# A token network with hybrid, sparse-attention and context-merging gated layers

A Trainium2 kernel in Tile, and a series of changes to it. Each change is traced through the code, then its result is given.

The kernel keeps 256 tokens of width 1024 in `x` and takes them through a hybrid layer, a sparse-attention layer, two feed-forward blocks and two calls of `layer2`, which also attend to a context stream. Weights stream in by DMA through `Weights`; ScalarE and VectorE split each piece into a high and a low float32r part, and `mm3` adds three matmuls per product in PSUM. The eight PSUM banks are shared as tags P (4 slots), Q (2) and R (2), the main stream using all three and the context's own `Env` only R; the merge of the two streams also gives the context tiles of Q. Python generators, combined and driven by `beside`, `chain` and `run`, fix the order in which the instructions of the two streams are written. The framework derives all semaphores and slot waits from that order, and `issue_after` adds edges on one engine.

## The inputs

The reference program's inputs, by name, type and shape:

~~~text
x: float32 [1, 256, 1024]
attn_norm: float32 [2, 1024]
ab_w_in: float32 [1, 1024, 3072]
conv_w: float32 [1, 4, 512]
conv_b: float32 [1, 512]
gate_a_w: float32 [1, 8, 64, 64]
gate_a_b: float32 [1, 512]
gate_x_w: float32 [1, 8, 64, 64]
gate_x_b: float32 [1, 512]
lru_lambda: float32 [1, 512]
ab_w_out: float32 [1, 1024, 1024]
nsa_w_in: float32 [1, 1024, 2608]
cmp_pe_k: float32 [1, 32, 64]
cmp_k_w1: float32 [1, 2048, 64]
cmp_k_w2: float32 [1, 64, 64]
cmp_pe_v: float32 [1, 32, 64]
cmp_v_w1: float32 [1, 2048, 64]
cmp_v_w2: float32 [1, 64, 64]
nsa_w_out: float32 [1, 1024, 1024]
ffn_norm: float32 [2, 1024]
ffn_w1: float32 [2, 1024, 2816]
ffn_w3: float32 [2, 1024, 2816]
ffn_w2: float32 [2, 2816, 1024]
final_norm: float32 [1024]
c_2: float32 [1, 1024]
ctx_2: float32 [1, 256, 1024]
c_ctx_2: float32 [1024]
norm_w_2: float32 [2, 1024]
w_ada_2: float32 [2, 1024, 3072]
b_ada_2: float32 [2, 3072]
w_in_2: float32 [2, 1024, 2816]
qn_a_2: float32 [2, 64]
kn_a_2: float32 [2, 64]
qn_d_2: float32 [2, 64]
kn_d_2: float32 [2, 64]
sink_d_2: float32 [2, 4]
w_fnet_2: float32 [2, 4, 64, 64]
w_sp_2: float32 [2, 4, 128, 128]
b_sp_2: float32 [2, 4, 128]
w_br_2: float32 [2, 4, 256, 1024]
w_merge_2: float32 [2, 1024, 4096]
b_merge_2: float32 [2, 4096]
w_out_2: float32 [2, 1024, 1024]
~~~

## The kernel

This version passes the check below. Parts that the changes do not touch are left out, as marked.

~~~python
from contextlib import ExitStack, contextmanager, nullcontext
from itertools import chain
import numpy as np
import concourse.bass as bass
import concourse.tile as tile
from concourse import mybir
from concourse._compat import with_exitstack
FT = mybir.dt.float32
FR = mybir.dt.float32r
AF = mybir.ActivationFunctionType
OP = mybir.AluOpType
AX = mybir.AxisListType
PSUM = bass.MemoryType.PSUM
D = 1024
S = 256
NM = 22
EPS = 1e-6
NEG = -1e30
def _ang(pos, rot, theta):
    inv = (np.float32(theta) ** (-np.arange(0, rot, 2, dtype=np.float32) / np.float32(rot))).astype(np.float32)
    return (np.asarray(pos, np.float32)[:, None] * inv).astype(np.float32)
def _cs(ang):
    c, s = np.cos(ang).astype(np.float32), np.sin(ang).astype(np.float32)
    return np.concatenate([c, c], -1), np.concatenate([-s, s], -1)
def _tok(a):
    a = np.asarray(a, np.float32)
    return a.reshape(2, 128, -1).transpose(1, 0, 2).reshape(128, -1)
def _tables():
# ... lines 29 to 46 left out
    cend = np.tile(np.concatenate([np.arange(15) * 16 + 31, np.zeros(17)]), 4)
# ... lines 48 to 76 left out
NSA_ORDER = [g * 4 + r for gp in range(2) for r in range(4) for g in (2 * gp, 2 * gp + 1)]
HEADS2 = [0, 2, 1, 3]
def _hcols(order, off=0):
    return np.concatenate([off + 64 * h + np.arange(64) for h in order])
def _f(w):
    m = w.shape[1] // 128
    a = w.reshape(8, 128, m, 128).transpose(2, 1, 0, 3)
    return [a[k].reshape(128, 1024) for k in range(m)]
def _t(w, step):
    k, n = w.shape
    a = w.reshape(k // 128 // step, step, 128, n).transpose(0, 2, 1, 3)
    return [a[j].reshape(128, step * n) for j in range(a.shape[0])]
# ... lines 89 to 100 left out
def _w2_cols():
    o = np.cumsum([0, 256, 128, 128, 256, 256, 128, 128, 256, 256, 256, 256, 256, 256])
    c = lambda k: np.arange(o[k], o[k + 1])
    return {
        "qkva": np.concatenate([_hcols(HEADS2, o[0]), c(1), c(2)]),
        "qkvd": np.concatenate([_hcols(HEADS2, o[4]), c(5), c(6)]),
        "cv": c(11),
        "kv": np.concatenate([c(1), c(2), c(5), c(6)]),
        "bf": c(8), "az": _hcols(HEADS2, o[3]), "dz": _hcols(HEADS2, o[7]), "bz": c(9), "cu": c(10), "cz": c(12),
    }
SHAPES = dict(
# ... lines 112 to 115 left out
def weight_plan(w):
    main = []
    def add(name, pieces):
        main.extend((name, p) for p in pieces)
# ... lines 120 to 126 left out
    def ffn(l):
        u1, u3, dn = _f(w["ffn_w1"][l]), _f(w["ffn_w3"][l]), _t(w["ffn_w2"][l], 1)
        for j in range(NM + 2):
            if j < NM:
                main.extend([("u", u1[j]), ("u", u3[j])])
            if j >= 2:
                main.append(("dn", dn[j - 2]))
# ... lines 134 to 138 left out
    cols = _w2_cols()
    def layer2(l, order, ahead):
        wi = w["w_in_2"][l]
        mg = _f(w["w_merge_2"][l])
        br = w["w_br_2"][l].copy()
        for r in (0, 1):
            br[r] = br[r][_hcols(HEADS2)]
        br = br.reshape(8, 128, 8, 128).transpose(2, 1, 0, 3)
        out = []
        for nm in order:
            c = wi[:, cols[nm]]
            out += [(nm, p) for p in (_t(c, 2) if nm[:3] == "qkv" else _t(c, 4) if nm == "cv" else _f(c))]
        for d in range(8 + ahead):
            if d < 8:
                out += [("mg", mg[8 * r + d]) for r in range(4)]
            if d >= ahead:
                out.append(("br", br[d - ahead].reshape(128, 1024)))
        return out + [("out2", p) for p in _t(w["w_out_2"][l], 1)]
# ... lines 157 to 162 left out
CTX_ORDER = ["qkva", "az", "qkvd", "dz", "bf", "bz", "cv", "cu", "cz"]
X_ORDER = ["qkva", "qkvd", "az", "dz", "bf", "bz", "cv", "cu", "cz"]
X_AHEAD = 1
ADA_ORDER = [(0, 0), (0, 1), (0, 2), (1, 0), (1, 1), (1, 2)]
def _plan_shapes():
    z = {k: np.broadcast_to(np.float32(0), v) for k, v in SHAPES.items()}
    return [[(n, p.shape[1]) for n, p in s] for s in weight_plan(z)]
def _colvec(v):
    return np.asarray(v).reshape(-1, 128).T
def _bd(w):
    n = w.shape[0] // 2
    o = np.zeros((128, n, 128), w.dtype)
    for k in range(n):
        o[:64, k, :64] = w[2 * k]
        o[64:, k, 64:] = w[2 * k + 1]
    return o.reshape(128, -1)
def _params(i):
# ... lines 180 to 200 left out
    for l in range(2):
        p[f"fnet{l}"] = _bd(i["w_fnet_2"][l])
        p[f"sp{l}"] = i["w_sp_2"][l].transpose(2, 0, 1).reshape(128, 512)
        p[f"bsp{l}"] = np.repeat(i["b_sp_2"][l].reshape(2, 2, 1, 128), 64, 2).reshape(2, 128, 128).transpose(
            1, 0, 2).reshape(128, 256)
    return p
def _rows(i):
    r = {}
    for l in range(2):
        r[f"attn_norm{l}"] = i["attn_norm"][l]
        r[f"ffn_norm{l}"] = i["ffn_norm"][l]
        r[f"b_ada{l}"] = i["b_ada_2"][l]
        for b in "ad":
            r[f"qk_{b}{l}"] = np.concatenate([np.tile(i[f"qn_{b}_2"][l], 4), np.tile(i[f"kn_{b}_2"][l], 2)])
        r[f"sink{l}"] = np.asarray(i["sink_d_2"][l])[HEADS2]
    r["final_norm"] = i["final_norm"]
    return r
def _pack(d, axis):
    at, o = {}, 0
    for k, v in d.items():
        at[k] = (o, v.shape[axis])
        o += v.shape[axis]
    return at, o
SMALL_SHAPES = dict(
    conv_w=(1, 4, 512), conv_b=(1, 512), gate_a_b=(1, 512), gate_x_b=(1, 512), lru_lambda=(1, 512), c_2=(1, 1024),
    c_ctx_2=(1024,), b_merge_2=(2, 4096), gate_a_w=(1, 8, 64, 64), gate_x_w=(1, 8, 64, 64), cmp_pe_k=(1, 32, 64),
    cmp_pe_v=(1, 32, 64), cmp_k_w1=(1, 2048, 64), cmp_v_w1=(1, 2048, 64), cmp_k_w2=(1, 64, 64),
    cmp_v_w2=(1, 64, 64), w_fnet_2=(2, 4, 64, 64), w_sp_2=(2, 4, 128, 128), b_sp_2=(2, 4, 128),
    attn_norm=(2, 1024), ffn_norm=(2, 1024), norm_w_2=(2, 1024), b_ada_2=(2, 3072), qn_a_2=(2, 64), kn_a_2=(2, 64),
    qn_d_2=(2, 64), kn_d_2=(2, 64), sink_d_2=(2, 4), final_norm=(1024,))
class Weights:
    def __init__(self, los, tc, big, raw, pair, src, plan, ahead=0):
        self.los, self.tc, self.nc, self.big, self.raw, self.pair, self.src, self.plan = los, tc, tc.nc, big, raw, pair, src, plan
        self.ahead, self.ready, self.slots, self.k, self.stash = ahead, [], [], 0, {}
        self.off = 0
        self.at = 0
    def keep(self, name, tags):
        at = [k for k in range(self.at, len(self.plan)) if self.plan[k][0] == name]
        self.stash.update(zip(at, tags))
    def load(self, name):
        n, w = self.plan[self.at]
        assert n == name, (n, name, self.at)
        t = self.raw.tile([128, 1024], FT, name="raw", tag="raw")
        self.nc.sync.dma_start(t[:, :w], self.src[self.off:self.off + 128 * w].rearrange("(p n) -> p n", p=128))
        self.off += 128 * w
        self.at += 1
        return t[:, :w]
    def piece(self, name, last=False):
        while len(self.ready) <= (0 if last else self.ahead) and self.at < len(self.plan):
            self.ready.append((self.plan[self.at][0], self.parts()))
        n, p = self.ready.pop(0)
        assert n == name, (n, name, self.at)
        return p
    def parts(self):
        src = self.load(self.plan[self.at][0])
        w = src.shape[1]
        self.k += 1
        tag = self.slots[self.k % len(self.slots)] if self.slots else self.stash.pop(self.at - 1, None)
        if tag:
            t = self.big.tile([128, 2, 1024], FR, name=tag, tag=tag)
            hi, lo = t[:, 0, :w], t[:, 1, :w]
        else:
            hi = self.pair.tile([128, 1024], FR, name="whi", tag="whi")[:, :w]
            lo = self.pair.tile([128, 1024], FR, name="wlo", tag="wlo")[:, :w]
        self.nc.scalar.activation(hi, src, AF.Copy)
        self.los.append(self.nc.vector.tensor_sub(lo, src, hi).ins)
        return hi, lo
@with_exitstack
def kernel_body(ctx: ExitStack, tc: tile.TileContext, x_in, ctx_in, wmain, wctx, wada, params, rows, tabs, out,
                           places, plan, nraw=4, npair=3, nring=6, nringc=4):
    nc = tc.nc
    pa, ra, ta = places
    cst = ctx.enter_context(tc.tile_pool(name="cst", bufs=1))
    raw = ctx.enter_context(tc.tile_pool(name="raw", bufs=nraw))
    pair = ctx.enter_context(tc.tile_pool(name="pair", bufs=npair))
    big = ctx.enter_context(tc.tile_pool(name="big", bufs=1))
    sml = ctx.enter_context(tc.tile_pool(name="sml", bufs=4))
    ps = ctx.enter_context(tc.tile_pool(name="ps", bufs=1, space=PSUM))
    los = []
    w_x, w_c, w_a = (Weights(los, tc, big, raw, pair, a, p, n) for a, p, n in zip((wmain, wctx, wada), plan, (1, 0, 0)))
    act, dve, pe, pool = nc.scalar, nc.vector, nc.tensor, nc.gpsimd
    def psum(tag):
        return ps.tile([128, 512], FT, name=tag, tag=tag, bufs={"P": 4, "Q": 2, "R": 2}[tag])
    def buf(tag, shape, dt=FT, bufs=1):
        return big.tile([128] + list(shape), dt, name=tag, tag=tag, bufs=bufs)
    def two(tag, shape, dt=FR):
        t = buf(tag, [2] + list(shape), dt)
        return t[:, 0], t[:, 1]
    class Env:
        def __init__(self, w, ring, bufs, acc, tr, sc, out):
            self.w, self.ring, self.bufs, self.acc, self.tr, self.sc, self.out = w, ring, bufs, acc, tr, sc, out
        def tmp(self, n, dt=FT):
            return big.tile([128, 520], dt, name=self.ring, tag=self.ring, bufs=self.bufs)[:, :n]
        def small(self, n, tag="s"):
            return sml.tile([128, 8], FT, name=tag, tag=self.ring, bufs=4 * self.bufs)[:, :n]
    X = Env(w_x, "ring", nring, "P", "Q", "R", "P")
    C = Env(w_c, "ringc", nringc, "R", "R", "R", "R")
    def group(keys, src, place, tag, pool_=None):
        o0 = place[keys[0]][0]
        n = place[keys[-1]][0] + place[keys[-1]][1] - o0
        t = (pool_ or big).tile([128, n], FT, name=tag, tag=tag)
        nc.sync.dma_start(t, src[:, o0:o0 + n])
        return [t[:, place[k][0] - o0:place[k][0] - o0 + place[k][1]] for k in keys]
    def row(key, tag):
        o, n = ra[key]
        t = big.tile([128, n], FT, name=tag, tag=tag)
        nc.sync.dma_start(t, rows[o:o + n].partition_broadcast(128))
        return t
    def row_part(env, key, o, n):
        t = env.tmp(n)
        o += ra[key][0]
        nc.sync.dma_start(t, rows[o:o + n].partition_broadcast(128))
        return t
    marks = [None, None, None]
    def split(src, hi, lo):
        marks[:2] = act.activation(hi, src, AF.Copy), dve.tensor_sub(lo, src, hi)
    @contextmanager
    def after_marks():
        with tc.issue_after(marks[0].ins), tc.issue_after(marks[1].ins):
            yield
    def mm3(o, l, r, first, last):
        pe.matmul(o, l[1], r[0], start=first, stop=False)
        pe.matmul(o, l[0], r[1], start=False, stop=False)
        pe.matmul(o, l[0], r[0], start=False, stop=last)
    def halves3(os, ls, rs):
        for k, (a, b) in enumerate(((1, 0), (0, 1), (0, 0))):
            for o, l, r in zip(os, ls, rs):
                pe.matmul(o, l[a], r[b], start=k == 0, stop=k == 2)
    def mm(o, l, r, first=True, last=True):
        pe.matmul(o, l, r, start=first, stop=last)
    def sub(p, *idx):
        return p[0][idx], p[1][idx]
    A = slice(None)
    rows128 = lambda t: slice(t * 128, t * 128 + 128)
    HALF = slice(0, 64), slice(64, 128)
    blk128 = lambda z: z.rearrange("p (k n) -> p k n", n=128)
    heads = lambda z: z.rearrange("p (h d) -> p h d", d=64)
    def bg(g, n=1):
        for _ in range(n):
            next(g, None)
    def run(g):
        while True:
            try:
                next(g)
            except StopIteration as e:
                return e.value
    def beside(g, *others):
        while True:
            try:
                next(g)
            except StopIteration as e:
                return e.value
            for o in others:
                next(o, None)
            yield
    def add(o, gate=None):
        return lambda t: resid(o, t, gate)
    def behind(seen):
        return tc.issue_after(los[seen]) if len(los) > seen else nullcontext()
    def rsqrt(env, ss, n, scale):
        v, r = env.small(n, "v"), env.small(n, "r")
        dve.tensor_scalar(v, ss, scale, EPS, OP.mult, OP.add)
        pool.tensor_tensor(r, v, mhalf[:, :n], OP.pow)
        return r
    def rms_factor(env, src, junk, after=None):
        ss, v, r = (env.small(2, k) for k in ("ss", "v", "r"))
        for c in range(2):
            act.activation(junk[:, c * 512:c * 512 + 512], src[:, c * 512:c * 512 + 512], AF.Square,
                           accum_out=ss[:, c:c + 1])
        with tc.issue_after(after.ins) if after else nullcontext():
            dve.tensor_scalar(v[:, 0:1], ss[:, 0:1], 1.0 / D, EPS, OP.mult, OP.add)
        dve.scalar_tensor_tensor(v[:, 1:2], ss[:, 1:2], 1.0 / D, v[:, 0:1], OP.mult, OP.add)
        marks[2] = pool.tensor_tensor(r[:, 0:1], v[:, 1:2], mhalf[:, 0:1], OP.pow)
        return r[:, 0:1]
    def rms_scale(dst, src, r, gain):
        if gain is None:
            return dve.tensor_scalar(dst, src, r, None, OP.mult)
        return dve.scalar_tensor_tensor(dst, src, r, gain, OP.mult, OP.mult)
    def norm_f(env, src, gain, mod, xtag, tags, pre=None, tr=None):
        p = buf(tags[0], [8, S], FR), buf(tags[1], [8, S], FR)
        xb = buf(xtag, [2, D])
        last = None
        for t in range(2):
            given = pre(t) if pre else None
            srcs, r, then = given or ([src[:, t, k * 512:k * 512 + 512] for k in range(2)],
                                      rms_factor(env, src[:, t], xb[:, t], last), None)
            yield
            for b in range(2):
                c = slice(512 * b, 512 * b + 512)
                last = rms_scale(xb[:, t, c], srcs[b], r, None if gain is None else gain[:, c])
                pt = psum(tr or env.tr)
                for j in range(4):
                    pe.transpose(pt[:, rows128(j)], xb[:, t, rows128(4 * b + j)], ident)
                hi, lo = sub(p, A, slice(4 * b, 4 * b + 4), rows128(t))
                v = blk128(pt)
                if mod is None:
                    split(v, hi, lo)
                else:
                    h = blk128(env.tmp(512))
                    f, sh = (z if z is None else z[:, 4 * b:4 * b + 4] for z in mod)
                    if sh is None:
                        dve.tensor_tensor(h, v, f.unsqueeze(2).to_broadcast([128, 4, 128]), OP.mult)
                    elif b == 0:
                        for j in range(4):
                            act.activation(h[:, j], v[:, j], AF.Identity, bias=sh[:, j:j + 1], scale=f[:, j:j + 1])
                    else:
                        dve.tensor_tensor(h, v, f.unsqueeze(2).to_broadcast([128, 4, 128]), OP.mult)
                        dve.tensor_tensor(h, h, sh.unsqueeze(2).to_broadcast([128, 4, 128]), OP.add)
                    split(h, hi, lo)
                if then:
                    then(b)
                yield
        return p
    def f_out(env, o, xf, name):
        f_mm(o, xf, env.w.piece(name))
    def f_mm(o, xf, wp):
        for k in range(8):
            mm3(o, sub(wp, A, rows128(k)), sub(xf, A, k), k == 0, k == 7)
    def f_two(env, xf, name, acc=None):
        o = psum(acc or env.acc)
        for j in range(2):
            f_out(env, o[:, j * S:(j + 1) * S], xf, name)
            yield
        return o
    def t_out(env, xf, name, n, step=2, own=None):
        o = [psum(env.acc), psum(env.acc)]
        wps = []
        def part(s, t):
            for j in range(step):
                k = s * step + j
                mm3(o[t][:, :n], sub(xf, A, k, rows128(t)), sub(wps[s], A, slice(j * n, j * n + n)), k == 0, k == 7)
        if own is not None:
            env.w.keep(name, ([None] * 3 + [own])[len(env.w.ready):])
        for s in range(8 // step):
            wps.append(env.w.piece(name))
            part(s, 0)
            if own is None:
                part(s, 1)
            yield
        if own is not None:
            for s in range(8 // step):
                part(s, 1)
        return o
    class Out:
        def __init__(self, env, nk, name, tags, own=(), ring=2):
            self.o = [[psum(tags[2 * g + c]) for c in range(2)] for g in range(len(tags) // 2)]
            self.env, self.k, self.nk, self.name, self.held, self.own, self.ring = env, 0, nk, name, [], own, ring
# ... lines 448 to 460 left out
        def flush(self, gs):
            for g in gs:
                for c in range(2):
                    for k, xks, wp in self.held:
                        mm3(self.o[g][c], sub(xks[g // 2], A, rows128(g % 2)),
                            sub(wp, A, slice(c * 512, c * 512 + 512)), k == 0, k == self.nk - 1)
    def gated_add(env, v, y, gate):
        t = env.tmp(512)
        dve.tensor_mul(t, y, gate)
        dve.tensor_add(v, v, t)
    def resid(o, t, gate=None, dst=None):
        if t == 1:
            o.flush(range(1, len(o.o)))
        for c in range(2):
            cs = slice(c * 512, (c + 1) * 512)
            v = x[:, t, cs]
            if gate is None:
                dve.tensor_add(v, v, o.o[t][c])
            else:
                gated_add(X, v, o.o[t][c], gate[:, cs])
            if dst is not None:
                nc.sync.dma_start(dst[:, t, cs], v)
    def rope(dst, src, tc_, ts_, h, b, c, ta_, tb_):
        n = 2 * b * c
        v3 = lambda z: z.rearrange("p h b a c -> p h (b a c)")
# ... lines 486 to 519 left out
    def recur_params(ga_b, gx_b, lam):
        sp2, sn4, e, s_, q_, u_, hb_a, hb_x = (cst.tile([128, 4], FT, name=f"lam{k}") for k in range(8))
# ... lines 522 to 540 left out
    def hybrid(hook):
# ... lines 542 to 550 left out
        ret_c, ret_s = group(("ret_c", "ret_s"), tabs, ta, "T2")
        def rotate(o, dst):
            r = buf("M1", [2, 512])
            for t in range(2):
# ... lines 555 to 614 left out
            def scores(i):
                ss = psum("R"), psum("R")
                for c, kc, qc in ((slice(0, 256), rows128(0), A), (slice(256, 384), rows128(1), rows128(1))):
                    for r0, s in zip(HALF, ss):
                        mm(s[:, c], kT[r0, i, kc], qT[r0, i, qc])
                return ss
# ... lines 621 to 689 left out
        def rope16(v, t, h):
            w = heads(v)[:, :, 0:16].rearrange("p h (b a c) -> p h b a c", b=1, a=2)
            s4 = lambda z: z.rearrange("p (h b a c) -> p h b a c", b=1, a=2, c=8)
            z = X.tmp(256)
            rope(w, w, nsa_c[:, t * 16:t * 16 + 16], nsa_s[:, t * 16:t * 16 + 16], h, 1, 8,
                 s4(z[:, :h * 16]), s4(z[:, 128:128 + h * 16]))
# ... lines 696 to 840 left out
        def scores(p, t):
            s = psum("P"), psum("P")
            c, w = ((slice(128, 384), S), (A, 512))[t]
            halves3([z[:, :w] for z in s], [sub(qT, r0, p, rows128(t)) for r0 in HALF],
                    [sub(kT, r0, p // 4, c) for r0 in HALF])
            return s
# ... lines 847 to 901 left out
    def modulation(parts, place=None, own=None):
        for l, j, names in parts:
# ... lines 904 to 912 left out
            for nm, a in zip(names, accs):
                if j < 2:
                    m = cst.tile([128, 8], FT, name=f"mod_{nm}{l}{j}")
# ... lines 916 to 932 left out
                yield
    def qk_norm(env, o, t, h, gain, dst, rot):
        n = h * 64
        sq = env.tmp(n)
# ... lines 937 to 939 left out
        r = rsqrt(env, ss, h, 1.0 / 64)
        seen = len(los)
        yield
        with behind(seen):
            d = env.tmp(n) if rot else dst
            dve.tensor_tensor(heads(d), heads(o), r.unsqueeze(2).to_broadcast([128, h, 64]), OP.mult)
        dve.tensor_mul(d, d, gain)
        if rot:
            v = lambda z: z.rearrange("p (h b a c) -> p h b a c", b=2, a=2, c=16)
            rope(v(dst), v(d), ax_c[:, t * 64:t * 64 + 64], ax_s[:, t * 64:t * 64 + 64], h, 2, 16,
                 v(sq), v(env.tmp(n)))
    def heads_in(env, o, l, br, rot, qT, kT, v):
        g = row_part(env, f"qk_{br}{l}", 0, 384)
        h = 6 if qT is not None else 2
        for t in range(2):
            d = env.tmp(h * 64)
            yield from qk_norm(env, o[t][0], t, h, g[:, (6 - h) * 64:], d, rot)
            act.activation(v[:, t], o[t][1], AF.Copy)
            if qT is not None:
                dve.tensor_scalar(d[:, :256], d[:, :256], 0.125, None, OP.mult)
            if env is X:
                yield
            pt = psum(env.tr)
            n = h // 2
            for j in range(n):
                pe.transpose(pt[:, rows128(j)], d[:, rows128(j)], ident)
            if qT is not None:
                split(blk128(pt[:, :256]), *sub(qT, A, A, rows128(t)))
            split(pt[:, rows128(n - 1)], *sub(kT, A, rows128(t)))
            yield
    def attend(env, qT, kT, vs, mask, sink, z, yb, base):
        nk, nj = S * len(kT), 2 * len(kT)
        one = env is C
        def probs(p, t):
            s = psum(env.sc), psum(env.sc)
            for i, kp in enumerate(kT):
                halves3([z[:, i * S:(i + 1) * S] for z in s], [sub(qT, r0, p, rows128(t)) for r0 in HALF],
                        [sub(kp, r0) for r0 in HALF])
            Es = []
            mx, rs = env.small(2, "mx"), env.small(2, "rs")
            sk = None if sink is None else sink[:, 2 * p:2 * p + 2]
            for h in range(2):
                c = slice(h, h + 1)
                E = env.tmp(513)
                Es.append(E)
                if mask is not None:
                    dve.tensor_tensor_reduce(E[:, :nk], s[h][:, :nk], mask[t], 1.0, sk[:, c], OP.add, OP.max, mx[:, c])
                    dve.tensor_copy(E[:, nk:nk + 1], sk[:, c])
                else:
                    dve.tensor_reduce(mx[:, c], s[h][:, :nk], AX.X, OP.max)
            if mask is None and sk is not None:
                dve.tensor_tensor(mx, mx, sk, OP.max)
            dve.tensor_scalar(mx, mx, -1.0, None, OP.mult)
            for h, E in enumerate(Es):
                c = slice(h, h + 1)
                if mask is not None:
                    act.activation(E[:, :nk + 1], E[:, :nk + 1], AF.Exp, bias=mx[:, c], accum_out=rs[:, c])
                else:
                    act.activation(E[:, :nk], s[h][:, :nk], AF.Exp, bias=mx[:, c], accum_out=rs[:, c])
                    if sk is not None:
                        act.activation(E[:, nk:nk + 1], sk[:, c], AF.Exp, bias=mx[:, c])
                        dve.tensor_add(rs[:, c], rs[:, c], E[:, nk:nk + 1])
            dve.reciprocal(rs, rs)
            for h, E in enumerate(Es):
                dve.tensor_scalar(E[:, :nk], E[:, :nk], rs[:, h:h + 1], None, OP.mult)
            return Es
        at = lambda zs, h, j: zs[(h * nj + j) // 4][:, rows128((h * nj + j) % 4)]
        units = [(p, t) for p in range(2) for t in range(2)]
        Es = {units[0]: probs(*units[0])}
        yield
        for k, (p, t) in enumerate(units):
            if not one and k < 3:
                Es[units[k + 1]] = probs(*units[k + 1])
            if not one and t == 0:
                o = psum(env.out)
            pts = [psum(env.tr) for _ in range(nj // 2)]
# ... lines 1016 to 1019 left out
            for i, pT in enumerate(pTs):
                if i == 0:
                    act.activation(pT, pts[i], AF.Copy)
                else:
                    dve.tensor_copy(pT, pts[i])
            yield
            if one:
                o = psum(env.out)
            for j in range(nj):
                for h, r0 in enumerate(HALF):
                    mm(o[r0, rows128(t)], vs[j][:, r0], at(pTs, h, j), j == 0, j == nj - 1)
            if one:
                dve.tensor_mul(yb[:, base + p, rows128(t)], o[:, rows128(t)], z[:, p, rows128(t)])
                if t == 1:
                    yield
                if k < 3:
                    Es[units[k + 1]] = probs(*units[k + 1])
                    yield
            elif t == 1:
                yf = env.tmp(S)
                dve.tensor_mul(yf, o[:, :S], z[:, p])
                split(yf, *sub(yb, A, base + p))
                yield
    def halves(z):
        return z.rearrange("p (m n) -> p m n", m=2)
    def fourier(env, f, z, fw, yb):
        pf = psum(env.tr)
        for m in range(2):
            mm(pf[:, m * 256:m * 256 + 128], dch_c, fw[:, rows128(m)])
            mm(pf[:, m * 256 + 128:m * 256 + 256], dch_s, fw[:, rows128(m)])
        ab = env.tmp(512)
        dve.tensor_copy(ab, pf)
        yield
        fab = []
        for t in range(2):
            o = psum(env.tr)
            for m in range(2):
                mm(o[:, m * 256:(m + 1) * 256], f[:, m, rows128(t)], ab[:, m * 256:(m + 1) * 256])
            fab.append(halves(env.tmp(512)))
            act.activation(fab[t], halves(o), AF.Copy)
            yield
        o = psum(env.tr)
        for m in range(2):
            for t in range(2):
                mm(o[:, m * S:(m + 1) * S], fab[t][:, m, 0:128], dft_c[:, t * S:(t + 1) * S], t == 0, False)
                mm(o[:, m * S:(m + 1) * S], fab[t][:, m, 128:256], dft_s[:, t * S:(t + 1) * S], False, t == 1)
        if env is C:
            dve.tensor_mul(yb[:, 4:6], halves(o), z)
        else:
            y = halves(env.tmp(512))
            dve.tensor_mul(y, halves(o), z)
            split(y, *sub(yb, A, slice(4, 6)))
        yield
    def spatial(env, cv, cu, cz, spw, bsp, yb):
        o = psum(env.tr)
        for m in range(2):
            for gi in range(4):
                r0 = slice(64 * (gi % 2), 64 * (gi % 2) + 64)
                c0 = (gi // 2) * S + m * 128
                mm(o[r0, c0:c0 + 128], cv[:, m, gi * 64:gi * 64 + 64], spw[:, rows128(gi)])
        y = env.tmp(512)
        bb = halves(bsp).unsqueeze(2).to_broadcast([128, 2, 2, 128])
        dve.tensor_tensor(y.rearrange("p (m c n) -> p m c n", m=2, c=2), o.rearrange("p (m c n) -> p m c n", m=2, c=2),
                          bb, OP.add)
        dve.tensor_mul(cu, cu, cz)
        y = halves(y)
        if env is C:
            dve.tensor_mul(yb[:, 6:8], y, cu)
        else:
            dve.tensor_mul(y, y, cu)
            split(y, *sub(yb, A, slice(6, 8)))
        yield
    class Stream:
        def __init__(self, h, yb, acc, gates, put):
            self.h, self.yb, self.acc, self.gates, self.put, self.sg = h, yb, acc, gates, put, {}
    def merge_gate(streams, l, d):
        for s in streams:
            s.sg[d] = s.gates(d)
        for r2 in range(2):
# ... lines 1099 to 1105 left out
            for s, o in zip(streams, os):
                for j in range(2):
                    bc = l * 32 + (2 * r2 + j) * 8 + d
                    act.activation(s.sg[d][r2][:, j], o[:, j * S:(j + 1) * S], AF.Tanh, bias=hb_mg[:, bc:bc + 1], scale=0.5)
            yield
    def merge_branch(streams, d):
        wp = X.w.piece("br")
        for s in streams:
            sg = s.sg.pop(d)
            for r2 in range(2):
                o = psum("Q")
                for j in range(2):
                    for k in range(2):
                        kk = 2 * (2 * r2 + j) + k
                        mm3(o[:, j * S:(j + 1) * S], sub(wp, A, rows128(kk)), s.yb(kk), k == 0, k == 1)
                dve.scalar_tensor_tensor(sg[r2], sg[r2], 1.0, halves(o), OP.add, OP.mult)
            dve.tensor_add(sg[0], sg[0], sg[1])
            s.put(d, sg[0][:, 0], sg[0][:, 1])
        yield
    def small_w(l, tag):
        return group((f"fnet{l}", f"sp{l}", f"bsp{l}"), params, pa, tag)
    def kv_of(o, i):
        return [(o[t][:, i * 256:i * 256 + 128], o[t][:, i * 256 + 128:i * 256 + 256]) for t in range(2)]
    def context():
# ... lines 1130 to 1132 left out
        nc.sync.dma_start(xc, ctx_in.rearrange("(t p) n -> p t n", p=128))
        h = yield from norm_f(C, xc, None, (mods["cc", 0, 1], mods["cc", 0, 0]), "C4", ("C0", "C1"))
        sink = row("sink0", "c_sink")
        yb = buf("C2", [8, S])
        kxb, vxb = buf("kc0", [2, 2, S], FR), buf("vc0", [2, 2, 128])
        scr = buf("C4", [4, 2, S])
        for i, br in enumerate("ad"):
            o = yield from t_out(C, h, "qkv" + br, 512)
            q = buf("cq", [2, 2, S], FR)
            qT, kT = (q[:, 0], q[:, 1]), (kxb[:, i, 0], kxb[:, i, 1])
            kv[br, 0] = kT, vxb[:, i]
            yield from heads_in(C, [(o[t][:, :384], o[t][:, 384:]) for t in range(2)], 0, br, False, qT, kT, vxb[:, i])
            o = yield from f_two(C, h, br + "z")
            act.activation(scr[:, i], halves(o), AF.Silu)
            yield from attend(C, qT, [kT], [vxb[:, i, 0], vxb[:, i, 1]], None, sink if br == "d" else None,
                              scr[:, i], yb, 2 * i)
        fw, spw, bsp = small_w(0, "C5")
        for nm, k, fn in (("bf", 2, AF.Copy), ("bz", 3, AF.Silu)):
            o = yield from f_two(C, h, nm)
            act.activation(scr[:, k], halves(o), fn)
        yield from fourier(C, scr[:, 2], scr[:, 3], fw, yb)
        o = yield from t_out(C, h, "cv", 256, 4)
        for t in range(2):
            act.activation(scr[:, 0, t], o[t][:, :S], AF.Gelu)
        for nm, k, fn in (("cu", 1, AF.Gelu), ("cz", 2, AF.Silu)):
            o = yield from f_two(C, h, nm)
            act.activation(scr[:, k], halves(o), fn)
        yield from spatial(C, scr[:, 0], scr[:, 1], scr[:, 2], spw, bsp, yb)
        return h, yb
    def context_kv(o):
        xc = buf("C2", [2, D])
# ... lines 1164 to 1168 left out
        yield
        h = yield from norm_f(C, xc, None, (mods["cc", 1, 1], mods["cc", 1, 0]), "C4", ("C0", "C1"))
        o = yield from t_out(C, h, "kvc", 512)
        kxb, vxb = buf("cq", [2, 2, S], FR), buf("vc1", [2, 2, 128])
        for i, br in enumerate("ad"):
            kv[br, 1] = (kxb[:, i, 0], kxb[:, i, 1]), vxb[:, i]
            yield from heads_in(C, kv_of(o, i), 1, br, False, None, *kv[br, 1])
    def layer2(l, hook, pre, cx, side):
        h = yield from norm_f(X, x, None, (mods["c", l, 1], mods["c", l, 0]), "M0", ("B0", "B1"), pre, tr="Q" if l == 0 else "P")
        sink = row(f"sink{l}", "x_sink")
        fw, spw, bsp = small_w(l, ("M0", "C5")[l])
        qb = buf("C4", [2, 2, 2, S], FR)
        kxb, vxb = buf(("cq", "M0")[l], [2, 2, S], FR), buf("T2", [2, 2, 128])
        qs, ks, vs = {}, {}, {}
        def qkv(i, br, own, other):
            o = yield from beside(t_out(X, h, "qkv" + br, 512, own=own), other, side)
            qs[br], kT = (qb[:, i, 0], qb[:, i, 1]), (kxb[:, i, 0], kxb[:, i, 1])
            ks[br] = [kT]
            vs[br] = [vxb[:, i, 0], vxb[:, i, 1]]
            return heads_in(X, [(o[t][:, :384], o[t][:, 384:]) for t in range(2)], l, br, True, qs[br], kT, vxb[:, i])
        hd = yield from qkv(0, "a", "C3", iter(()))
        hd = chain(hd, (yield from qkv(1, "d", None, hd)))
        fa, fb = buf("M1", [4, 2, S]), buf("fp", [2, 2, S], FT, 2)
        cv = buf("fp", [2, S], FT, 2)
        yb = buf("C3", [8, S], FR), buf("M4", [8, S], FR)
        place = {"az": (fa[:, 0], AF.Silu), "dz": (fa[:, 1], AF.Silu), "bz": (fa[:, 2], AF.Silu),
                 "cz": (fa[:, 3], AF.Silu), "bf": (fb[:, 0], AF.Copy), "cu": (fb[:, 1], AF.Gelu)}
        masks = [win[:, t] for t in range(2)]
        def attn():
            run(side)
            for br in "ad":
                kc, vc = kv[br, l]
                ks[br].insert(0, kc)
                vs[br][:0] = [vc[:, 0], vc[:, 1]]
            yield from attend(X, qs["a"], ks["a"], vs["a"], None, None, fa[:, 0], yb, 0)
            yield from attend(X, qs["d"], ks["d"], vs["d"], masks, sink, fa[:, 1], yb, 2)
        work = chain(hd, attn())
        def f_group(nm, acc=X.acc):
            o = yield from f_two(X, h, nm, acc)
            dst, fn = place[nm]
            act.activation(dst, halves(o), fn)
        n1, n2, n3 = ((1, 1, 1), (1, 0, 2))[l]
        yield from beside(f_group("az", "R" if l == 0 else "P"), side, *[work] * n1)
        yield from beside(f_group("dz"), side, *[work] * n1)
        for nm in ("bf", "bz"):
            yield from beside(f_group(nm), side, *[work] * n2)
        o = yield from beside(t_out(X, h, "cv", 256, 4), side, *[work] * n3)
        for t in range(2):
            act.activation(cv[:, t], o[t][:, :S], AF.Gelu)
        for nm in ("cu", "cz"):
            yield from beside(f_group(nm), side, *[work] * n3)
        rest = chain(work, fourier(X, fb[:, 0], fa[:, 2], fw, yb), spatial(X, cv, fb[:, 1], fa[:, 3], spw, bsp, yb))
        ym = buf("M0", [8, S], FR), buf("C4", [8, S], FR)
        def x_gates(d):
            sg = buf((("C5", "F0"), ("C2", "F0"))[l][d % 2], [4, S])
            return sg[:, 0:2], sg[:, 2:4]
        def x_put(d, a, b):
            y = X.tmp(S)
            dve.tensor_add(y, a, b)
            split(y, *sub(ym, A, d))
        streams = [Stream(h, lambda k: sub(yb, A, k), "P", x_gates, x_put)]
        if cx is not None:
            hc, yc = cx[0]
            yms = []
            def c_put(d, a, b):
                if d % 4 == 0:
                    yms.append(buf("fp", [4, S], FT, 2))
                dve.tensor_add(yms[-1][:, d % 4], a, b)
            yc_hi, yc_lo = buf("M1", [8, S], FR), [None, None]
            streams.append(Stream(hc, lambda k: (yc_hi[:, k], yc_lo[k // 4][:, k % 4]), "R", lambda d: [halves(C.tmp(512)) for _ in range(2)], c_put))
        for d in range(8 + X_AHEAD):
            if d < 8:
                yield from beside(merge_gate(streams, l, d), rest, rest)
            if d == X_AHEAD:
                yield from rest
                if cx is not None:
                    yc_lo[:] = buf("kc0", [4, S], FR), buf("cq", [4, S], FR)
                    for k in range(0, 8, 2):
                        split(yc[:, k:k + 2], yc_hi[:, k:k + 2], yc_lo[k // 4][:, k % 4:k % 4 + 2])
# ... lines 1248 to 1250 left out
        if cx is not None:
            yh = buf("C0", [8, S], FR), buf("C1", [8, S], FR)
            for k in range(0, 8, 2):
                split(yms[k // 4][:, k % 4:k % 4 + 2], *sub(yh, A, slice(k, k + 2)))
        o = Out(X, 8, "out2", "PPPP" if cx is None else "PPPPQQRR", ("C3", "M4", "M1"), 1)
        for k in range(8):
            o.step(sub(ym, A, k), *([] if cx is None else [sub(yh, A, k)]))
            yield
        return o
    x = cst.tile([128, 2, D], FT, name="x")
    xv = x_in.rearrange("(t p) n -> p t n", p=128)
    warm = cst.tile([128, 1], FT, name="warm")
    pool.memset(warm, 0.0)
    act.activation(warm, warm, AF.Tanh)
    for c in range(2):
        nc.sync.dma_start(x[:, 0, c * 512:c * 512 + 512], xv[:, 0, c * 512:c * 512 + 512])
    ident, mhalf = group(("ident", "mhalf"), tabs, ta, "ident", cst)
    pvec = group(("conv_w", "conv_b", "ga_b", "gx_b", "lam", "c", "cc", "b_ada", "norm_w", "b_mg", "an0"), params, pa, "pvec", cst)
    nc.sync.dma_start(x[:, 1], xv[:, 1])
    b_ada, norm_w = pvec[7:9]
    hb_mg = cst.tile([128, 64], FT, name="hb_mg")
    mods, kv = {nm: cst.tile([128, 8], FT, name="silu_" + nm) for nm in ("c", "cc")}, {}
    o = run(hybrid(lambda: None))
    ones, dft_c, dft_s, dch_c, dch_s, ax_c, ax_s = group(
        ("ones", "dft_c", "dft_s", "dch_c", "dch_s", "ax_c", "ax_s"), tabs, ta, "tabs", cst)
    both = ("c", "cc")
    m = modulation([(0, 0, both), (0, 1, both)])
    def first(j, n):
        with tc.issue_after(marks[1].ins) if j == 0 else nullcontext():
            bg(m, n)
    c = context()
    cx = []
    def side_by(n):
        for _ in range(n):
            try:
                next(c)
            except StopIteration as e:
                if e.value is not None:
                    cx.append(e.value)
                break
    w_c.slots = ["M1", "M2", "M3"]
    o = run(ffn(0, "C1", lambda j: (first(j, 0 if j < 0 else 2), side_by(0 if j < 8 else 2)), add(o)))
    run(m)
    w_c.slots = []
    o = run(nsa(lambda p=None: side_by(0 if p is None or p < 0 else 1), add(o)))
    late, gates = buf("M3", [2, D]), two("M2", [D], FT)
    win = late[:, 0].rearrange("p (t n) -> p t n", t=2)
    nc.sync.dma_start(late[:, 0], tabs[:, ta["win_m"][0]:ta["win_m"][0] + 1024])
    m = modulation([(0, 2, both), (1, 0, both), (1, 1, both)], {"c": late[:, 1], "cc": gates[0]})
    w_c.slots = ["M1", "M0", None]
    o = run(ffn(1, "M1", lambda j: (first(j, 0 if j < 0 else 1 + j % 2),
                                    side_by(6 if j < 0 else 2 if j % 2 else 0)), add(o)))
    run(m)
# ... lines 1304 to 1323 left out
        def then(b):
            with tc.issue_after(marks[0].ins):
                act.activation(x[:, t, cs[b]], xg[b], AF.Copy, scale=r[:, 0:1])
# ... lines 1327 to 1338 left out
def places():
    z = {k: np.broadcast_to(np.float32(0), v) for k, v in SMALL_SHAPES.items()}
    return _pack(_params(z), 1)[0], _pack(_rows(z), 0)[0], _pack(_tables(), 1)[0]
def arrays_of(inputs):
    i = {k: np.asarray(v) for k, v in inputs.items()}
    main, other, ada = (np.concatenate([p.ravel() for _, p in s]) for s in weight_plan(i))
    return {
        "x": i["x"][0], "ctx": i["ctx_2"][0],
        "wmain": main, "wctx": other, "wada": ada,
        "params": np.concatenate(list(_params(i).values()), 1), "rows": np.concatenate(list(_rows(i).values())),
        "tabs": np.concatenate(list(_tables().values()), 1),
    }
def kernel(**inputs):
# ... lines 1352 to 1355 left out
    aps = [nc.dram_tensor(k, a.shape, mybir.dt.from_np(a.dtype), kind="ExternalInput").ap() for k, a in arrays.items()]
    aps.append(nc.dram_tensor("out_0_dram", (S, D), FT, kind="ExternalOutput").ap())
# ... lines 1358 to 1362 left out
~~~

## The check

Each version is built for the chip and then run in the instruction-level simulator with its race detector on. The run must end, and the outputs must be finite and agree with the reference within bounds. A version can fail by a data race (a PSUM bank conflict among them), a semaphore race, a deadlock, NaN or inf, wrong values, a read of memory that it has not written, or a refusal by the build. The simulator fills memory that was never written with NaN and refuses most reads of bytes that still belong to an earlier tile. Tile gives a tile its slot at its first write; tiles of one tag take their slots in the order in which the code first writes them, while other ready work may be reordered; a deadlock over slots is found when the kernel is built.

## Change 1, to the kernel above

~~~diff
--- before.py
+++ after.py
@@ -311,7 +311,7 @@
         o += ra[key][0]
         nc.sync.dma_start(t, rows[o:o + n].partition_broadcast(128))
         return t
-    marks = [None, None, None]
+    marks = [None] * 4
     def split(src, hi, lo):
         marks[:2] = act.activation(hi, src, AF.Copy), dve.tensor_sub(lo, src, hi)
     @contextmanager
@@ -353,6 +353,9 @@
             for o in others:
                 next(o, None)
             yield
+    def silu2(dst, o):
+        act.activation(dst, o, AF.Tanh, scale=0.5)
+        dve.scalar_tensor_tensor(dst, dst, 1.0, o, OP.add, OP.mult)
     def add(o, gate=None):
         return lambda t: resid(o, t, gate)
     def behind(seen):
@@ -971,7 +974,8 @@
         nk, nj = S * len(kT), 2 * len(kT)
         one = env is C
         def probs(p, t):
-            s = psum(env.sc), psum(env.sc)
+            tag = env.sc if one or t == 0 else env.out
+            s = psum(tag), psum(tag)
             for i, kp in enumerate(kT):
                 halves3([z[:, i * S:(i + 1) * S] for z in s], [sub(qT, r0, p, rows128(t)) for r0 in HALF],
                         [sub(kp, r0) for r0 in HALF])
@@ -993,9 +997,9 @@
             for h, E in enumerate(Es):
                 c = slice(h, h + 1)
                 if mask is not None:
-                    act.activation(E[:, :nk + 1], E[:, :nk + 1], AF.Exp, bias=mx[:, c], accum_out=rs[:, c])
+                    marks[3] = act.activation(E[:, :nk + 1], E[:, :nk + 1], AF.Exp, bias=mx[:, c], accum_out=rs[:, c])
                 else:
-                    act.activation(E[:, :nk], s[h][:, :nk], AF.Exp, bias=mx[:, c], accum_out=rs[:, c])
+                    marks[3] = act.activation(E[:, :nk], s[h][:, :nk], AF.Exp, bias=mx[:, c], accum_out=rs[:, c])
                     if sk is not None:
                         act.activation(E[:, nk:nk + 1], sk[:, c], AF.Exp, bias=mx[:, c])
                         dve.tensor_add(rs[:, c], rs[:, c], E[:, nk:nk + 1])
@@ -1029,7 +1033,8 @@
                 for h, r0 in enumerate(HALF):
                     mm(o[r0, rows128(t)], vs[j][:, r0], at(pTs, h, j), j == 0, j == nj - 1)
             if one:
-                dve.tensor_mul(yb[:, base + p, rows128(t)], o[:, rows128(t)], z[:, p, rows128(t)])
+                dve.scalar_tensor_tensor(yb[:, base + p, rows128(t)], o[:, rows128(t)], 0.5, z[:, p, rows128(t)],
+                                         OP.mult, OP.mult)
                 if t == 1:
                     yield
                 if k < 3:
@@ -1037,7 +1042,7 @@
                     yield
             elif t == 1:
                 yf = env.tmp(S)
-                dve.tensor_mul(yf, o[:, :S], z[:, p])
+                dve.scalar_tensor_tensor(yf, o[:, :S], 0.5, z[:, p], OP.mult, OP.mult)
                 split(yf, *sub(yb, A, base + p))
                 yield
     def halves(z):
@@ -1143,7 +1148,7 @@
             kv[br, 0] = kT, vxb[:, i]
             yield from heads_in(C, [(o[t][:, :384], o[t][:, 384:]) for t in range(2)], 0, br, False, qT, kT, vxb[:, i])
             o = yield from f_two(C, h, br + "z")
-            act.activation(scr[:, i], halves(o), AF.Silu)
+            silu2(scr[:, i], halves(o))
             yield from attend(C, qT, [kT], [vxb[:, i, 0], vxb[:, i, 1]], None, sink if br == "d" else None,
                               scr[:, i], yb, 2 * i)
         fw, spw, bsp = small_w(0, "C5")
@@ -1175,6 +1180,8 @@
             yield from heads_in(C, kv_of(o, i), 1, br, False, None, *kv[br, 1])
     def layer2(l, hook, pre, cx, side):
         h = yield from norm_f(X, x, None, (mods["c", l, 1], mods["c", l, 0]), "M0", ("B0", "B1"), pre, tr="Q" if l == 0 else "P")
+        with tc.issue_after(marks[0].ins):
+            act.activation(warm, warm, AF.Exp)
         sink = row(f"sink{l}", "x_sink")
         fw, spw, bsp = small_w(l, ("M0", "C5")[l])
         qb = buf("C4", [2, 2, 2, S], FR)
@@ -1191,8 +1198,7 @@
         fa, fb = buf("M1", [4, 2, S]), buf("fp", [2, 2, S], FT, 2)
         cv = buf("fp", [2, S], FT, 2)
         yb = buf("C3", [8, S], FR), buf("M4", [8, S], FR)
-        place = {"az": (fa[:, 0], AF.Silu), "dz": (fa[:, 1], AF.Silu), "bz": (fa[:, 2], AF.Silu),
-                 "cz": (fa[:, 3], AF.Silu), "bf": (fb[:, 0], AF.Copy), "cu": (fb[:, 1], AF.Gelu)}
+        place = {"az": fa[:, 0], "dz": fa[:, 1], "bz": fa[:, 2], "cz": fa[:, 3], "bf": fb[:, 0], "cu": fb[:, 1]}
         masks = [win[:, t] for t in range(2)]
         def attn():
             run(side)
@@ -1205,8 +1211,17 @@
         work = chain(hd, attn())
         def f_group(nm, acc=X.acc):
             o = yield from f_two(X, h, nm, acc)
-            dst, fn = place[nm]
-            act.activation(dst, halves(o), fn)
+            if nm in ("az", "dz"):
+                silu2(place[nm], halves(o))
+            else:
+                act.activation(place[nm], halves(o), AF.Copy)
+        def late_acts():
+            with tc.issue_after(marks[3].ins):
+                first = act.activation(fa[:, 2:4], fa[:, 2:4], AF.Silu)
+            with tc.issue_after(first.ins):
+                for z in (cv, fb[:, 1]):
+                    act.activation(z, z, AF.Gelu)
+            yield
         n1, n2, n3 = ((1, 1, 1), (1, 0, 2))[l]
         yield from beside(f_group("az", "R" if l == 0 else "P"), side, *[work] * n1)
         yield from beside(f_group("dz"), side, *[work] * n1)
@@ -1214,10 +1229,10 @@
             yield from beside(f_group(nm), side, *[work] * n2)
         o = yield from beside(t_out(X, h, "cv", 256, 4), side, *[work] * n3)
         for t in range(2):
-            act.activation(cv[:, t], o[t][:, :S], AF.Gelu)
+            act.activation(cv[:, t], o[t][:, :S], AF.Copy)
         for nm in ("cu", "cz"):
             yield from beside(f_group(nm), side, *[work] * n3)
-        rest = chain(work, fourier(X, fb[:, 0], fa[:, 2], fw, yb), spatial(X, cv, fb[:, 1], fa[:, 3], spw, bsp, yb))
+        rest = chain(work, late_acts(), fourier(X, fb[:, 0], fa[:, 2], fw, yb), spatial(X, cv, fb[:, 1], fa[:, 3], spw, bsp, yb))
         ym = buf("M0", [8, S], FR), buf("C4", [8, S], FR)
         def x_gates(d):
             sg = buf((("C5", "F0"), ("C2", "F0"))[l][d % 2], [4, S])
~~~

The change builds the az and dz gates in attention from Tanh through silu2, moves their 0.5 into attend, puts the main stream's t == 1 scores in env.out, and defers other activations to late_acts. Two things are to be checked: whether the four P slots serve scores, o and the interleaved accumulators without a circular wait, and whether every silu2 result is halved exactly once.

`attend` starts from `work = chain(hd, attn())` only when `hd` is exhausted, so all reads of the qkv tiles stand earlier in the code. Beside it `f_two` holds one P tile, `merge_gate` one for the main stream, or `t_out` two. `probs(p, 1)` writes two P tiles, and their readers, the maximum and the unmasked `AF.Exp`, stand inside `probs`. `o = psum(env.out)` takes its slot at its first `mm`, after those readers, and its last reader at `t == 1` stands before the next `probs(p, 1)`. At most 2 + 2 = 4 tiles are open at once, or 2 + 1 = 3 with `o`. Four slots suffice in program order, so no circle of waits exists.

`silu2` leaves (tanh(o/2) + 1)·o, which is twice silu(o), in `scr[:, i]`, `fa[:, 0]` and `fa[:, 1]`. `attend` multiplies each by 0.5 once, in the `one` branch or under `elif t == 1`.

`bz` and `cz` are copied and get `AF.Silu` in `late_acts`, which `rest` runs after every `f_group` and before `fourier` and `spatial`; those multiply without 0.5.

Verdict: it passes the check.

Result: the version passed the check.

## Change 2, on top of change 1

This one passes the check and is taken as given; a later change starts from it.

~~~diff
--- before.py
+++ after.py
@@ -229,8 +229,8 @@
     attn_norm=(2, 1024), ffn_norm=(2, 1024), norm_w_2=(2, 1024), b_ada_2=(2, 3072), qn_a_2=(2, 64), kn_a_2=(2, 64),
     qn_d_2=(2, 64), kn_d_2=(2, 64), sink_d_2=(2, 4), final_norm=(1024,))
 class Weights:
-    def __init__(self, los, tc, big, raw, pair, src, plan, ahead=0):
-        self.los, self.tc, self.nc, self.big, self.raw, self.pair, self.src, self.plan = los, tc, tc.nc, big, raw, pair, src, plan
+    def __init__(self, los, tc, home, raw, pair, src, plan, ahead=0):
+        self.los, self.tc, self.nc, self.home, self.raw, self.pair, self.src, self.plan = los, tc, tc.nc, home, raw, pair, src, plan
         self.ahead, self.ready, self.slots, self.k, self.stash = ahead, [], [], 0, {}
         self.off = 0
         self.at = 0
@@ -257,7 +257,7 @@
         self.k += 1
         tag = self.slots[self.k % len(self.slots)] if self.slots else self.stash.pop(self.at - 1, None)
         if tag:
-            t = self.big.tile([128, 2, 1024], FR, name=tag, tag=tag)
+            t = self.home(tag).tile([128, 2, 1024], FR, name=tag, tag=tag)
             hi, lo = t[:, 0, :w], t[:, 1, :w]
         else:
             hi = self.pair.tile([128, 1024], FR, name="whi", tag="whi")[:, :w]
@@ -274,15 +274,22 @@
     raw = ctx.enter_context(tc.tile_pool(name="raw", bufs=nraw))
     pair = ctx.enter_context(tc.tile_pool(name="pair", bufs=npair))
     big = ctx.enter_context(tc.tile_pool(name="big", bufs=1))
+    gap = ctx.enter_context(tc.tile_pool(name="gap", bufs=1))
+    off = ctx.enter_context(tc.tile_pool(name="off", bufs=1))
+    odd = ctx.enter_context(tc.tile_pool(name="odd", bufs=1))
     sml = ctx.enter_context(tc.tile_pool(name="sml", bufs=4))
     ps = ctx.enter_context(tc.tile_pool(name="ps", bufs=1, space=PSUM))
     los = []
-    w_x, w_c, w_a = (Weights(los, tc, big, raw, pair, a, p, n) for a, p, n in zip((wmain, wctx, wada), plan, (1, 0, 0)))
+    def home(tag):
+        if tag[:2] == "n_" or tag in ("T2", "c_sink", "x_sink", "ring", "ringc"):
+            return odd
+        return off if tag in ("B0", "B1", "C0", "C1", "C3", "M4", "kc0", "cq") else big
+    w_x, w_c, w_a = (Weights(los, tc, home, raw, pair, a, p, n) for a, p, n in zip((wmain, wctx, wada), plan, (1, 0, 0)))
     act, dve, pe, pool = nc.scalar, nc.vector, nc.tensor, nc.gpsimd
     def psum(tag):
         return ps.tile([128, 512], FT, name=tag, tag=tag, bufs={"P": 4, "Q": 2, "R": 2}[tag])
     def buf(tag, shape, dt=FT, bufs=1):
-        return big.tile([128] + list(shape), dt, name=tag, tag=tag, bufs=bufs)
+        return home(tag).tile([128] + list(shape), dt, name=tag, tag=tag, bufs=bufs)
     def two(tag, shape, dt=FR):
         t = buf(tag, [2] + list(shape), dt)
         return t[:, 0], t[:, 1]
@@ -290,7 +297,7 @@
         def __init__(self, w, ring, bufs, acc, tr, sc, out):
             self.w, self.ring, self.bufs, self.acc, self.tr, self.sc, self.out = w, ring, bufs, acc, tr, sc, out
         def tmp(self, n, dt=FT):
-            return big.tile([128, 520], dt, name=self.ring, tag=self.ring, bufs=self.bufs)[:, :n]
+            return odd.tile([128, 520], dt, name=self.ring, tag=self.ring, bufs=self.bufs)[:, :n]
         def small(self, n, tag="s"):
             return sml.tile([128, 8], FT, name=tag, tag=self.ring, bufs=4 * self.bufs)[:, :n]
     X = Env(w_x, "ring", nring, "P", "Q", "R", "P")
@@ -298,12 +305,12 @@
     def group(keys, src, place, tag, pool_=None):
         o0 = place[keys[0]][0]
         n = place[keys[-1]][0] + place[keys[-1]][1] - o0
-        t = (pool_ or big).tile([128, n], FT, name=tag, tag=tag)
+        t = (pool_ or home(tag)).tile([128, n], FT, name=tag, tag=tag)
         nc.sync.dma_start(t, src[:, o0:o0 + n])
         return [t[:, place[k][0] - o0:place[k][0] - o0 + place[k][1]] for k in keys]
     def row(key, tag):
         o, n = ra[key]
-        t = big.tile([128, n], FT, name=tag, tag=tag)
+        t = home(tag).tile([128, n], FT, name=tag, tag=tag)
         nc.sync.dma_start(t, rows[o:o + n].partition_broadcast(128))
         return t
     def row_part(env, key, o, n):
@@ -1274,8 +1281,9 @@
         return o
     x = cst.tile([128, 2, D], FT, name="x")
     xv = x_in.rearrange("(t p) n -> p t n", p=128)
-    warm = cst.tile([128, 1], FT, name="warm")
+    warm = cst.tile([128, 80], FT, name="warm")[:, :1]
     pool.memset(warm, 0.0)
+    pool.memset(gap.tile([128, 16], FT, name="gap"), 0.0)
     act.activation(warm, warm, AF.Tanh)
     for c in range(2):
         nc.sync.dma_start(x[:, 0, c * 512:c * 512 + 512], xv[:, 0, c * 512:c * 512 + 512])
~~~

## Change 3, to the kernel above

~~~diff
--- before.py
+++ after.py
@@ -311,7 +311,7 @@
         o += ra[key][0]
         nc.sync.dma_start(t, rows[o:o + n].partition_broadcast(128))
         return t
-    marks = [None, None, None]
+    marks = [None] * 4
     def split(src, hi, lo):
         marks[:2] = act.activation(hi, src, AF.Copy), dve.tensor_sub(lo, src, hi)
     @contextmanager
@@ -353,6 +353,9 @@
             for o in others:
                 next(o, None)
             yield
+    def silu2(dst, o):
+        act.activation(dst, o, AF.Tanh, scale=0.5)
+        dve.scalar_tensor_tensor(dst, dst, 1.0, o, OP.add, OP.mult)
     def add(o, gate=None):
         return lambda t: resid(o, t, gate)
     def behind(seen):
@@ -971,7 +974,8 @@
         nk, nj = S * len(kT), 2 * len(kT)
         one = env is C
         def probs(p, t):
-            s = psum(env.sc), psum(env.sc)
+            tag = env.sc if one or t == 0 else env.out
+            s = psum(tag), psum(tag)
             for i, kp in enumerate(kT):
                 halves3([z[:, i * S:(i + 1) * S] for z in s], [sub(qT, r0, p, rows128(t)) for r0 in HALF],
                         [sub(kp, r0) for r0 in HALF])
~~~

The change lengthens marks, defines silu2 without calling it, and takes the main stream's t == 1 scores in probs from env.out instead of env.sc. Two things are to be checked: whether the P slots for scores, attend's o and the f_two and t_out accumulators can be granted in first-write order, and whether the context stream's score tiles keep the tag R.

P has four slots, and a tile takes one at its first write. `attend` begins after `hd`, so the reads of the qkv tiles precede it in the code. While it runs, `f_two` keeps one P tile open, `merge_gate` one for the main stream, or `t_out` for `cv` two. `probs(0, 1)` and `probs(1, 1)` each add two, and the reductions and `AF.Exp` that read `s[h]` are written before `probs` returns. `o` is first written by the `mm` after that, and `dve.tensor_mul(yf, o[:, :S], z[:, p])` is its last reader, ahead of the next `t == 1` scores. The open P tiles number at most 2 + 2 = 4, or 2 + 1 = 3 with `o`. Each first write needs only a slot that earlier lines release.

For the context `one = env is C` is true, so `tag` is `env.sc`, which `C = Env(w_c, "ringc", nringc, "R", "R", "R", "R")` sets to R. Its pair of scores is read inside `probs` as well.

`marks[:2]` and `marks[2]` index the longer list unchanged, and `silu2` is only defined, so every product keeps its operands.

Verdict: it passes the check.

Result: the version passed the check.

## Change 4, on top of change 1

~~~diff
--- before.py
+++ after.py
@@ -1148,7 +1148,7 @@
             kv[br, 0] = kT, vxb[:, i]
             yield from heads_in(C, [(o[t][:, :384], o[t][:, 384:]) for t in range(2)], 0, br, False, qT, kT, vxb[:, i])
             o = yield from f_two(C, h, br + "z")
-            silu2(scr[:, i], halves(o))
+            act.activation(scr[:, i], halves(o), AF.Silu)
             yield from attend(C, qT, [kT], [vxb[:, i, 0], vxb[:, i, 1]], None, sink if br == "d" else None,
                               scr[:, i], yb, 2 * i)
         fw, spw, bsp = small_w(0, "C5")
~~~

The change computes the context's az and dz gates in scr[:, i] with one Silu activation instead of silu2. Two things are to be checked: whether the R tile o is read by the activation before attend's scores take its slot, and whether the scale of scr[:, i] and the factor that attend applies to z together give yb the gated product.

`o = yield from f_two(C, h, br + "z")` returns one R tile with both halves written. `act.activation(scr[:, i], halves(o), AF.Silu)` is its only reader here, and it stands before the call of `attend`. The two score tiles of `probs(0, 0)` need both R slots, so the second of them waits for that read. The tile is read intact.

The activation leaves silu(o) in `scr[:, i]`. `attend` receives it as `z`, and its `one` branch is `dve.scalar_tensor_tensor(yb[:, base + p, rows128(t)], o[:, rows128(t)], 0.5, z[:, p, rows128(t)],` with two multiplies. That factor belongs to a gate of twice silu, which `silu2` delivered in the version it starts from. Here the product is 0.5 · o · silu.

With `base` 0 and 2 and `p` 0 and 1, blocks 0 to 3 of the eight in `yb` come out at half their value, while `fourier` and `spatial` fill blocks 4 to 7 at full scale. Layer 0 merges this `yc` into the context's `o`; `context_kv(o)` fills `kv[br, 1]`, and the main stream's second layer attends to wrong keys and values.

Verdict: it gives wrong values.

Result: the version gave wrong values.

~~~text
output 0 (1, 256, 1024): relative error 5.523e-02 (under 2e-2 is asked for); farthest at (0, 210, 344): 92.79974365234375 for -9.59848403930664
~~~

## Change 5, on top of change 1

~~~diff
--- before.py
+++ after.py
@@ -1033,8 +1033,7 @@
                 for h, r0 in enumerate(HALF):
                     mm(o[r0, rows128(t)], vs[j][:, r0], at(pTs, h, j), j == 0, j == nj - 1)
             if one:
-                dve.scalar_tensor_tensor(yb[:, base + p, rows128(t)], o[:, rows128(t)], 0.5, z[:, p, rows128(t)],
-                                         OP.mult, OP.mult)
+                dve.tensor_mul(yb[:, base + p, rows128(t)], o[:, rows128(t)], z[:, p, rows128(t)])
                 if t == 1:
                     yield
                 if k < 3:
@@ -1042,7 +1041,7 @@
                     yield
             elif t == 1:
                 yf = env.tmp(S)
-                dve.scalar_tensor_tensor(yf, o[:, :S], 0.5, z[:, p], OP.mult, OP.mult)
+                dve.tensor_mul(yf, o[:, :S], z[:, p])
                 split(yf, *sub(yb, A, base + p))
                 yield
     def halves(z):
~~~

The change replaces both scalar_tensor_tensor products with 0.5 in attend by plain tensor_mul of o and z. Two things are to be checked: whether the scale at which scr[:, i] and fa[:, 0:2] hold the gates is the one that yb needs after a plain product, and whether each tensor_mul takes at most one tensor input from PSUM.

`silu2` writes `act.activation(dst, o, AF.Tanh, scale=0.5)` and then (dst + 1.0) · o. Since silu(o) is o · (1 + tanh(o/2)) / 2, the stored value is twice silu(o). `context` fills `scr[:, i]` this way, and `f_group` fills `fa[:, 0]` for `az` and `fa[:, 1]` for `dz`. Both branches of `attend` now form o · z with no factor, so each product is 2 · o · silu, with the silu taken of the az or dz tile from `f_two` and not of attend's `o`. The gates hold the wrong scale for a plain product.

Each `dve.tensor_mul` reads `o`, a PSUM tile, and `z`, a slice of an SBUF tile. That is one PSUM tensor input, which the Trainium skill's PSUM page allows, so this place holds and the operands are read correctly.

In the main stream, `split(yf, *sub(yb, A, base + p))` puts the doubled values in blocks 0 to 3. In `merge_branch`, `kk = 2 * (2 * r2 + j) + k` gives exactly those blocks to `r2` 0, so two of the four branches enter the merge doubled in both layers, and in the context for layer 0. The result added to `x` is wrong.

Verdict: it gives wrong values.

Result: the version gave wrong values.

~~~text
output 0 (1, 256, 1024): relative error 3.404e-01 (under 2e-2 is asked for); farthest at (0, 64, 842): -4.803016662597656 for 417.5311279296875
~~~

## Change 6, on top of change 2

~~~diff
--- before.py
+++ after.py
@@ -1049,7 +1049,7 @@
                     yield
             elif t == 1:
                 yf = env.tmp(S)
-                dve.scalar_tensor_tensor(yf, o[:, :S], 0.5, z[:, p], OP.mult, OP.mult)
+                dve.tensor_mul(yf, o[:, :S], z[:, p])
                 split(yf, *sub(yb, A, base + p))
                 yield
     def halves(z):
@@ -1155,7 +1155,7 @@
             kv[br, 0] = kT, vxb[:, i]
             yield from heads_in(C, [(o[t][:, :384], o[t][:, 384:]) for t in range(2)], 0, br, False, qT, kT, vxb[:, i])
             o = yield from f_two(C, h, br + "z")
-            silu2(scr[:, i], halves(o))
+            act.activation(scr[:, i], halves(o), AF.Silu)
             yield from attend(C, qT, [kT], [vxb[:, i, 0], vxb[:, i, 1]], None, sink if br == "d" else None,
                               scr[:, i], yb, 2 * i)
         fw, spw, bsp = small_w(0, "C5")
~~~

The change uses a plain tensor_mul for the main stream's gated product in attend and computes the context's scr[:, i] gate with Silu. Two things are to be checked: whether the scale of fa[:, 0] and fa[:, 1] suits the product written to yf, and whether the scale of scr[:, i] suits the 0.5 that remains in attend's context branch.

`f_group` calls `silu2(place[nm], halves(o))` for `az` and `dz`, so `fa[:, 0]` and `fa[:, 1]` hold (tanh(o/2) + 1) · o, twice silu(o). The main branch of `attend` is now `dve.tensor_mul(yf, o[:, :S], z[:, p])`, so `yf` is the attention output times twice the gate. `split` stores it in blocks 0 to 3 of `yb`, and `merge_branch` reads these for `r2` 0. Two of the four branches are doubled in each of the two layers.

`scr[:, i]` is now written by `AF.Silu` and holds silu(o) itself. The `one` branch keeps `0.5` in its `scalar_tensor_tensor`, so the context's blocks 0 to 3 are half of what they should be. This is a second fault, of the opposite sign.

The comparison sees both only in the output. The doubled product lies on the direct path, through `ym` and the `out2` product that is added to `x`, in both layers. The halved one arrives by the detour of layer 0's merged context and `kv[br, 1]`, so the first already suffices to make the values wrong.

Verdict: it gives wrong values.

Result: the version gave wrong values.

~~~text
output 0 (1, 256, 1024): relative error 3.386e-01 (under 2e-2 is asked for); farthest at (0, 64, 842): 23.671527862548828 for 417.5311279296875
~~~

## Change 7, on top of change 1

~~~diff
--- before.py
+++ after.py
@@ -974,8 +974,7 @@
         nk, nj = S * len(kT), 2 * len(kT)
         one = env is C
         def probs(p, t):
-            tag = env.sc if one or t == 0 else env.out
-            s = psum(tag), psum(tag)
+            s = psum(env.sc), psum(env.sc)
             for i, kp in enumerate(kT):
                 halves3([z[:, i * S:(i + 1) * S] for z in s], [sub(qT, r0, p, rows128(t)) for r0 in HALF],
                         [sub(kp, r0) for r0 in HALF])
~~~

The change makes probs take both score tiles from env.sc for every unit of both streams. Two things are to be checked: whether the two R slots can pass between the main stream's scores, the az accumulator of layer 0 and the context stream's tiles without a circular wait, and whether marks[3] still names an Exp that late_acts can be issued after.

All four units now call `psum(env.sc)`, tag R in both streams. The reductions and `AF.Exp` that read a pair of scores stand inside its `probs` call, ahead of the next pair's first write. In layer 0 the `az` tile is R too: `f_two` yields twice, so `work` takes two steps, while `heads_in` for "d" alone has six yields ahead of `attn()`. No score is therefore written until `silu2` has read that tile. `run(side)` exhausts the side stream before `attend` starts. The merge's second stream also uses R, and the Tanh that frees its tile needs no score tile. A score can wait on it, but it waits at most on scores that stand earlier in the code, so no circle closes.

`probs` assigns `marks[3]` in both arms of `if mask is not None`, and the diff leaves those lines alone. `rest` runs `late_acts()` after `work`, so by then `marks[3]` names the masked Exp of branch "d". That Exp and the Silu issued after it are both ScalarE activations, and the edge points forward in the code.

Verdict: it passes the check.

Result: the version passed the check.
